# A change to a kernel

A Trainium2 kernel in Tile. Each change is traced through the code before it is run; then its result is given, and at the end why.

## The inputs

From the reference program:

~~~python
D_MODEL = 1024
BATCH = 1
SEQ = 512
DEPTH = 1
GRID_W = 64
CTX_LEN = 256
NA_HEAD_DIM = 64
N_NA_HEADS = (D_MODEL // 2) // NA_HEAD_DIM
NA_WIDTH = N_NA_HEADS * NA_HEAD_DIM
NA_WIN_H = 8
NA_WIN_W = 16
NA_QBLOCK_W = 16
NA_KSPAN_W = NA_QBLOCK_W + NA_WIN_W
ROPE_BASE = 10000.0
HG_DK = 128
HG_DV = 128
N_HG_HEADS = (D_MODEL // 2) // HG_DV
HG_KEY_WIDTH = N_HG_HEADS * HG_DK
HG_WIDTH = N_HG_HEADS * HG_DV
HG_CHUNK = 32
MIX_WIDTH = NA_WIDTH + HG_WIDTH
IN_COLS = 3 * NA_WIDTH + 3 * HG_KEY_WIDTH + 2 * HG_WIDTH
N_EXPERTS = 16
EC_CAPACITY_FACTOR = 2
D_EXPERT = ((8 * D_MODEL // 3 + 63) // 64) * 64
RMS_EPS = 1e-6
kernel_name = 'hybrid_na_hgrn2_ec_diffusion_block'
_drawn_inputs = setup_inputs
def setup_inputs(seed: int = 0) -> dict:
    key = jax.random.key(seed)
    ks = jax.random.split(key, 19)
    nrm = jax.random.normal
    d = D_MODEL
    f32 = jnp.float32
    return {
        'x': nrm(ks[0], (BATCH, SEQ, d), f32),
        'c': nrm(ks[1], (BATCH, d), f32),
        'ctx': nrm(ks[2], (BATCH, CTX_LEN, d), f32),
        'c_ctx': nrm(ks[3], (d,), f32),
        'w_mod': 0.5 * d ** -0.5 * nrm(ks[4], (DEPTH, d, 6 * d), f32),
        'b_mod': 0.01 * nrm(ks[5], (DEPTH, 6 * d), f32),
        'g_pre1': 1.0 + 0.05 * nrm(ks[6], (DEPTH, d), f32),
        'g_post1': 1.0 + 0.05 * nrm(ks[7], (DEPTH, d), f32),
        'g_pre2': 1.0 + 0.05 * nrm(ks[8], (DEPTH, d), f32),
        'g_post2': 1.0 + 0.05 * nrm(ks[9], (DEPTH, d), f32),
        'w_in': d ** -0.5 * nrm(ks[10], (DEPTH, d, IN_COLS), f32),
        'w_out': MIX_WIDTH ** -0.5 * nrm(ks[11], (DEPTH, MIX_WIDTH, d), f32),
        'na_rpb': 0.1 * nrm(ks[12], (DEPTH, N_NA_HEADS, 2 * NA_WIN_H - 1, 2 * NA_WIN_W - 1), f32),
        'hg_lb_logits': 0.5 * nrm(ks[13], (DEPTH + 1, HG_KEY_WIDTH), f32),
        'hg_norm': 1.0 + 0.05 * nrm(ks[14], (DEPTH, HG_DV), f32),
        'w_router': d ** -0.5 * nrm(ks[15], (DEPTH, d, N_EXPERTS), f32),
        'w_gate': d ** -0.5 * nrm(ks[16], (DEPTH, N_EXPERTS, d, D_EXPERT), f32),
        'w_up': d ** -0.5 * nrm(ks[17], (DEPTH, N_EXPERTS, d, D_EXPERT), f32),
        'w_down': D_EXPERT ** -0.5 * nrm(ks[18], (DEPTH, N_EXPERTS, D_EXPERT, d), f32),
    }
def setup_inputs(seed=0):
    import zlib
    import numpy as np
    out = dict(_drawn_inputs(seed))
    spreads = {}
    factors = {'g_post2': 3.807, 'na_rpb': 3.149}
    for name, (base, spread) in spreads.items():
        noise = np.random.default_rng([zlib.crc32(name.encode()), seed]).standard_normal(out[name].shape)
        drawn = base * np.exp(spread * noise) if base else spread * noise
        out[name] = jnp.asarray(drawn.astype(out[name].dtype))
    for name, factor in factors.items():
        out[name] = (out[name] * factor).astype(out[name].dtype)
    return out
~~~

## The kernel

This version passes the check below. Parts that the changes do not touch are left out, as marked.

~~~python
from contextlib import ExitStack
import numpy as np
import concourse.bass as bass
import concourse.tile as tile
from concourse import mybir
from concourse._compat import with_exitstack
F32 = mybir.dt.float32
F32R = mybir.dt.float32r
BF16 = mybir.dt.bfloat16
U32 = mybir.dt.uint32
I32 = mybir.dt.int32
AF = mybir.ActivationFunctionType
OP = mybir.AluOpType
PSUM = bass.MemoryType.PSUM
D = 1024
KT = D // 128
SEQ = 512
CTX = 256
NT = SEQ + CTX
# ... lines 20 to 23 left out
NE = 16
CAP = 64
# ... lines 26 to 28 left out
COLS = {"qn": 0, "kn": 512, "vn": 1024, "qh": 1536, "zf": 2048, "zb": 2560, "ih": 3072, "gh": 3584}
C_ID = 0
C_IOTA = 128
C_WIN = C_IOTA + 64
C_RC = C_WIN + 96
# ... lines 34 to 53 left out
    for v, (j, c0) in enumerate(((0, 0), (1, 8), (3, 32))):
# ... lines 55 to 61 left out
    same = s // CH == k // CH
# ... lines 63 to 78 left out
    return np.stack(m, axis=1).astype(np.float32)
# ... lines 80 to 83 left out
def moe_block(ctx: ExitStack, tc: tile.TileContext, I, out, dbg=None):
    nc = tc.nc
    dbg = dbg or {}
    V, S, G, T = nc.vector, nc.scalar, nc.gpsimd, nc.tensor
    def pool(name, bufs=1, side=None, space=None):
# ... lines 89 to 100 left out
    def big(shape, name, dt=F32):
        return heap.tile(list(shape), dt, name=name, tag="h8", bufs=NSLOT)
# ... lines 103 to 105 left out
    def mmt(shape=(128, 512)):
        return pst(shape, "mm", 2)
    def aux(shape=(128, 512)):
        return pst(shape, "aux", 4)
    def otl(shape=(128, 512)):
        return pst(shape, "o", 2)
    side, side2 = [], []
    def tick(n=1, of=side):
        for _ in range(n):
            while of:
                try:
                    next(of[0])
                    break
                except StopIteration:
                    of.pop(0)
    def slot(n=3):
        tick(n)
        tick(1, side2)
    def drain():
        while side2:
            tick(1, side2)
        while side:
            tick()
    cst_cm, cst = pool("cst", side="left")
    cc = cst.tile([128, C_RC], F32, name="cc")
# ... lines 131 to 133 left out
    ident = cc[:, C_ID:C_ID + 128]
# ... lines 135 to 152 left out
    def rnorm_of(ss0, ss1, rs):
        V.tensor_scalar(rs, ss0, ss1, D * EPS, op0=OP.add, op1=OP.add)
        G.tensor_tensor(rs, rs, pm05[:, 0:1], op=OP.pow)
    def rstd_of(ss, rs, n, of=D):
# ... lines 157 to 175 left out
    raws, wparts = {}, {}
    def load(u):
        if u < len(ulist):
            name, half = ulist[u]
            c0 = COLS[name] + 256 * half
            raws[u] = big((128, KT, 256), "wraw")
            nc.sync.dma_start(raws[u], I["w_in"][c0 // 256])
    def split(u, k0=0, k1=KT):
        if u < len(ulist):
            if k0 == 0:
                wparts[u] = big((128, KT, 256), "whi", F32R), big((128, KT, 256), "wlo", F32R)
            hi, lo = (w[:, k0:k1] for w in wparts[u])
            raw = raws[u][:, k0:k1]
# ... lines 189 to 202 left out
    junk = ep.tile([128, D], F32, name="junk")
    def mean_x(i):
        S.activation(junk, xt[i], AF.Square, accum_out=ss[:, i:i + 1])
# ... lines 206 to 225 left out
    xT = ep.tile([128, KT, NT], F32, name="xT")
# ... lines 227 to 287 left out
    def modulated(s, ks, t0, t1):
        for k in ks:
            x = xT[:, k, t0:t1]
            hi, lo = hT(0, k, t0, t1), hT(1, k, t0, t1)
# ... lines 292 to 383 left out
    def mod_rest(rows):
        for b in range(2):
            part = big((128, 2048), "part")
# ... lines 387 to 418 left out
    at = []
# ... lines 420 to 432 left out
    def hgrn_head(h, fks, q, v):
        X = {}
        for d in range(2):
            X[d] = {}
        for d in range(2):
# ... lines 438 to 445 left out
            V.tensor_tensor_scan(out=bc, data0=one_r, data1=bc, initial=0.0, op0=OP.mult, op1=OP.add)
        yield
        for d in range(2):
            x, bb = X[d], X[d]["bb"]
            x["ee"] = ee = t2k("ee")
            S.activation(ee, bb[:, 0:512], AF.Exp)
            x["kd"] = kd = gp.tile([128, NT], F32, name="kd", bufs=2)
            S.activation(kd[:, 0:512], bb[:, 0:512], AF.Exp, scale=-1.0)
            last = 512 if d else 767
            S.activation(kd[:, 512:768], bb[:, 512:768], AF.Exp, scale=-1.0, bias=bb[:, last:last + 1])
        yield
        for d in range(2):
            x, fk = X[d], fks[d]
            ee, kd = x["ee"], x["kd"]
            x["qx"] = qx = gp.tile([128, 4, 224], F32, name="qx", bufs=2)
# ... lines 461 to 464 left out
            e = gp.tile([128, 4, 4], F32, name="e", bufs=2)
            pre = gp.tile([128, 4, 4], F32, name="pre", bufs=2)
            suf = gp.tile([128, 4, 4], F32, name="suf", bufs=2)
            x["dt"] = dt_ = gp.tile([128, 4], F32, name="dt", bufs=2)
# ... lines 469 to 471 left out
            G.tensor_mul(chunks(ke), chunks(kd[:, 0:512]),
                         e.rearrange("p t i -> p (t i)")[:, :, None].to_broadcast([128, 16, CH]))
            q0v = q0.rearrange("p t (i c) -> p t i c", c=CH)
            i2 = sorted([o[2], o[3]])
            for n, i in enumerate(i2):
                pi = i + 1 if d else i - 1
                G.tensor_mul(qx[:, :, o2 + CH * n:o2 + CH * n + CH], q0v[:, :, i, :],
                             e[:, :, pi, None].to_broadcast([128, 4, CH]))
            n3 = i2.index(o[3])
            G.tensor_mul(qx[:, :, o3:o3 + CH], qx[:, :, o2 + CH * n3:o2 + CH * n3 + CH],
                         e[:, :, o[1], None].to_broadcast([128, 4, CH]))
# ... lines 483 to 487 left out
            G.tensor_mul(chunks(kt), chunks(ke),
                         suf.rearrange("p t i -> p (t i)")[:, :, None].to_broadcast([128, 16, CH]))
# ... lines 490 to 495 left out
            for t in range(4):
                G.tensor_mul(chunks(qt)[:, 4 * t:4 * t + 4], q0v[:, t],
                             pre[:, t, :, None].to_broadcast([128, 4, CH]))
            yield
        order = [[0, 1, 2, 3], [3, 2, 1, 0]]
        for d in range(2):
            x = X[d]
            pA = aux((128, 4, 128))
            for t in range(4):
                T.matmul(pA[:, t], x["kd"][:, t * 128:(t + 1) * 128], x["q0"][:, t], start=True, stop=True)
            V.copy_predicated(at[d], maskf[d][:, None, :].to_broadcast([128, 4, 128]), pA)
            yield
        for d in range(2):
            x = X[d]
            x0 = 0 if d else 32
            groups = ((0, 0, 32), (32, 0, 64), (96, 0, 96)) if d else ((0, 32, 96), (96, 64, 64), (160, 96, 32))
            for t2 in range(2):
                pX = aux((128, 2, 192))
                for i in range(2):
                    t = 2 * t2 + i
                    T.matmul(pX[:, i], x["ke"][:, t * 128:(t + 1) * 128], x["qx"][:, t, x0:x0 + 192],
                             start=True, stop=True)
                for src, dst, n in groups:
                    V.copy_predicated(at[d][:, 2 * t2:2 * t2 + 2, dst:dst + n],
                                      maskx[d][:, None, src:src + n].to_broadcast([128, 2, n]),
                                      pX[:, :, src:src + n])
                yield
        for d in range(2):
            x = X[d]
            pT = aux((128, 3, 128))
            for n, t in enumerate(order[d][:3]):
                T.transpose(pT[:, n], x["kt"][:, t * 128:(t + 1) * 128], ident)
            pT2 = aux((128, 2, 128))
            for t in range(2):
                T.transpose(pT2[:, t], x["kd"][:, 512 + 128 * t:640 + 128 * t], ident)
            x["kT"] = kT = gp.tile([128, 5, 128], F32, name="kT", bufs=1)
            S.activation(kT[:, 0:3], pT, AF.Copy)
            S.activation(kT[:, 3:5], pT2, AF.Copy)
            yield
            pS = aux((128, 4, 128))
            T.matmul(pS[:, 3], kT[:, 3], v[:, 4], start=True, stop=False)
            T.matmul(pS[:, 3], kT[:, 4], v[:, 5], start=False, stop=True)
            for n, t in enumerate(order[d][:3]):
                T.matmul(pS[:, n], kT[:, n], v[:, t], start=True, stop=True)
            x["st"] = st = t2k("st", (128, 4, 128))
            V.tensor_copy(st[:, order[d][0]], pS[:, 3])
            for n in range(3):
                a, b = order[d][n], order[d][n + 1]
                V.scalar_tensor_tensor(st[:, b], st[:, a], x["dt"][:, a:a + 1], pS[:, n], op0=OP.mult, op1=OP.add)
# ... lines 545 to 547 left out
        po = otl((128, 4, 128))
        for t in range(4):
            T.matmul(po[:, t], both[:, t], v[:, t], start=(t == 0), stop=False, skip_group_check=True)
            for d in range(2):
                x = X[d]
                T.matmul(po[:, t], x["qt"][:, t * 128:(t + 1) * 128], x["st"][:, t], start=False, stop=(d == 1),
# ... lines 554 to 556 left out
        so = gp.tile([128, 4], F32, name="so", bufs=2)
        ro = gp.tile([128, 4], F32, name="ro", bufs=2)
        for t in range(4):
            S.activation(y[:, t], po[:, t], AF.Square, accum_out=so[:, t:t + 1])
        rstd_of(so, ro, 4, 128)
        for t in range(4):
            V.scalar_tensor_tensor(y[:, t], po[:, t], ro[:, t:t + 1], gate[:, t, h], op0=OP.mult, op1=OP.mult)
# ... lines 564 to 566 left out
        pY = aux((128, 512))
        for t in range(4):
            T.transpose(pY[:, t * 128:(t + 1) * 128], y[:, t], ident)
# ... lines 570 to 572 left out
    def hgrn_pair(pr, fk, qs, vs):
        S.preload_act_table_set("natural_log_exp_and_others")
        for f in range(2):
            yield from hgrn_head(2 * pr + f, [fk[0][f], fk[1][f]], qs[f], vs[:, :, f * 128:(f + 1) * 128])
    for pr in range(2):
# ... lines 578 to 580 left out
        for f in range(2):
            q = gp.tile([128, 4, 128], F32, name="q", bufs=4)
            p = feat(w, f, 0, 512)
            S.activation(q, p.rearrange("p (t c) -> p t c", t=4), AF.Copy)
            qs.append(q)
# ... lines 586 to 589 left out
        for t2 in range(3):
            p = mmt((128, 2, 256))
# ... lines 592 to 596 left out
        for d in range(2):
            w = begin(u)
            u += 1
            for f in range(2):
                k_ = gp.tile([128, NT], F32, name="fk", bufs=4)
                for t0, t1 in ((0, 512), (512, 768)):
                    p = feat(w, f, t0, t1)
                    S.activation(k_[:, t0:t1], p, AF.Sigmoid)
                    if t0:
                        tick(1)
# ... lines 607 to 609 left out
                V.tensor_scalar(k_, k_, omlb[:, h:h + 1], lb[:, h:h + 1], op0=OP.mult, op1=OP.add)
                fk[d].append(k_)
        side.append(hgrn_pair(pr, fk, qs, vs))
# ... lines 613 to 619 left out
        V.stream_shuffle(t2, src, mask=swap)
# ... lines 621 to 624 left out
    kvc = big((128, 2, 4, 256), "kvc")
    kctx = kvc[:, 0]
    vc = kvc[:, 1].rearrange("p a b -> p (a b)").rearrange("p (t f) -> p t f", t=2)
    for half in range(2):
        w = begin(u)
        u += 1
        for f in range(2):
            hp = 2 * half + f
            p = feat(w, f, 0, 512)
            t1, t2 = rope(p, t2k)
            G.tensor_add(krot[:, hp], t1, t2)
            slot()
            p = feat(w, f, 512, 768)
            S.activation(kctx[:, hp], p, AF.Copy)
            tick(1)
    vd = dram([8, 8, 8, 512], F32, name="vd")
    vnat = big((128, 4, 512), "vnat")
    for half in range(2):
        w = begin(u)
        u += 1
        for t2 in range(3):
            p = mmt((128, 2, 256))
            for i in range(2):
                toks(w, (2 * t2 + i) * 128, p[:, i])
            c = slice(256 * half, 256 * half + 256)
            if t2 < 2:
                V.tensor_copy(vnat[:, 2 * t2:2 * t2 + 2, c], p)
            else:
                S.activation(vc[:, :, c], p, AF.Copy)
            slot()
    for t in range(4):
        for i in range(2):
            nc.sync.dma_start(vd[:, 2 * t + i], vnat[64 * i:64 * i + 64, t])
    vnat = None
    drain()
    gate = None
    close(g_cm)
    k_cm, keep = pool("keep", side="right")
    bef = keep.tile([128, 7, 128], BF16, name="bef")
    nc.gpsimd.dma_start(bef, I["bef"])
    before = [bef[:, 3 - j:7 - j].rearrange("p b c -> p (b c)") for j in range(4)]
    n_cm, np_ = pool("na", side="right")
    ve = big((128, 4, 512), "ve")
    vo = big((128, 3, 512), "vo")
# ... lines 669 to 684 stand in the diff
            for wx, lx in ((0, 0), (1, 0), (0, 1)):
                for k in range(2):
                    T.matmul(p, lhs[lx][:, 2 * k2 + k], w[k2][wx][:, k, n * 512:(n + 1) * 512],
                             start=(m == 0), stop=(m == 11))
                    m += 1
    qb = [big((128, 4, 2, 2, 128), f"qb{i}") for i in range(2)]
    def n2k(name):
# ... lines 692 to 729 stand in the diff
    def att_b(s):
        pT = aux((128, 4, 128))
        for i in range(4):
            T.transpose(pT[:, i], s[:, i * 128:(i + 1) * 128], ident)
        sT = np_.tile([128, 4, 128], F32, name="sT", bufs=4)
        S.activation(sT, pT, AF.Copy)
        return sT
    def att_c(j, hp, sT):
        if hp == 0:
            pos[j] = otl((128, 4, 128))
        for i in range(4):
            vv = vt[j][i] if i < 2 else vc[:, i - 2]
# ... lines 742 to 763 stand in the diff
    att = attention()
    for half in range(2):
        w = begin(u)
        u += 1
        for f in range(2):
            hp = 2 * half + f
            p = feat(w, f, 0, 512)
            qs_ = n2k("qsc")
            S.activation(qs_, p, AF.Copy, scale=-0.125)
            t1, t2 = rope(qs_, n2k)
            a1, a2, a3 = (a.rearrange("p (r j q) -> p r j q", r=8, j=4) for a in (t1, t2, qs_))
            for j in range(4):
                dst = qb[j // 2][:, hp, 0, j % 2].rearrange("p (r q) -> p r q", q=16)
                G.tensor_add(dst, a1[:, :, j], a2[:, :, j])
            for i in range(2):
                dst = qb[i][:, hp, 1].rearrange("p j (r q) -> p r j q", q=16)
                S.activation(dst, a3[:, :, 2 * i:2 * i + 2], AF.Copy)
            if half:
                next(att)
            else:
                for h in (2 * f, 2 * f + 1):
                    S.activation(mhi[:, h], mixh[:, h], AF.Copy)
                    V.tensor_sub(mlo[:, h], mixh[:, h], mhi[:, h].bitcast(F32))
        if half == 0:
            mixh = None
# ... lines 789 to 794 stand in the diff
        for j in range(4):
            for n in range(2):
                p = mmt()
# ... lines 798 to 804 stand in the diff
    wo_na = []
    gx = big((128, 2, D), "gx")
    g1, xr1 = gx[:, 0], gx[:, 1]
    def modrow(v):
        return modd.rearrange("b (v h) c -> (b v) (h c)", v=2)[v:v + 1]
    def gain(t, v):
        nc.sync.dma_start(t, modrow(v).to_broadcast([128, D]))
    gain(g1, 0)
    ssT = keep.tile([128, 2, KT], F32, name="ssT")
    sh2T, s2T = ssT[:, 0], ssT[:, 1]
# ... lines 815 to 833 stand in the diff
        for n in range(2):
            c = slice(n * 512, (n + 1) * 512)
            if hp == 0:
# ... lines 837 to 854 stand in the diff
        S.activation(a, a, AF.Exp, bias=sm[:, 1:2], accum_out=sm[:, 2:3])
        if between:
            between()
        V.reciprocal(sm[:, 3:4], sm[:, 2:3])
# ... lines 859 to 871 stand in the diff
        junk = junk3[:, 0:512]
        for n, c in enumerate(halves):
            p = mmt()
            outproj(p, (nhi, nlo), wo_na, n)
            V.tensor_add(x1[:, c], p, x1[:, c])
            S.activation(junk, x1[:, c], AF.Square, accum_out=sj[:, n:n + 1])
            yield
        for c in halves:
            V.tensor_mul(x1[:, c], x1[:, c], g1[:, c])
        rnorm_of(sj[:, 0:1], sj[:, 1:2], sj[:, 2:3])
        yield
# ... lines 883 to 894 stand in the diff
    s3 = keep.tile([128, 16], F32, name="s3")
    ax3 = np_.tile([128, NE], F32, name="ax3")
    def before_last():
        nc.gpsimd.dma_start(xr3, I["xb"][384:512, :])
        yield
        for n, c in enumerate(halves):
            S.activation(junk3[:, 0:512], xr3[:, c], AF.Square, accum_out=s3[:, 14 + n:15 + n])
        V.tensor_scalar(s3[:, 13:14], s3[:, 14:15], s3[:, 15:16], D * EPS, op0=OP.add, op1=OP.add)
        for pr_ in router(xr3):
            if pr_ is None:
# ... lines 905 to 929 stand in the diff
        G.tensor_tensor(q(7), q(7), pm05[:, 0:1], op=OP.pow)
        a = affs[:, 3]
        V.scalar_tensor_tensor(a, pr_, q(2), ax3, op0=OP.mult, op1=OP.add)
        def rows_of(n):
            c = halves[n]
            V.scalar_tensor_tensor(x1[:, c], x1[:, c], q(2), xr3[:, c], op0=OP.mult, op1=OP.add)
        rows_of(0)
        V.scalar_tensor_tensor(a, a, q(7), cr, op0=OP.mult, op1=OP.add)
# ... lines 938 to 943 stand in the diff
        n = c1 - c0
        full = keep.tile([128, 512], BF16, name="cmp", bufs=1)
        for i, j in enumerate(rows):
            a = affs[:, j, e:e + 1]
            q = 256 * (i % 2) if n == 128 else 0
            junk = full[:, q:q + n]
            V.tensor_scalar(junk, row[:, c0:c1], a, 0.0, op0=OP.is_gt, op1=OP.add,
                            accum_out=rk[:, j, part:part + 1])
            junk = full[:, q + 128:q + 256] if n == 128 else junk
            V.scalar_tensor_tensor(junk, row[:, c0:c1], a, before[j][:, c0:c1], op0=OP.is_equal, op1=OP.mult,
                                   accum_out=rk[:, j, part + 1:part + 2])
    def spread(e, row, j0, j1):
# ... lines 956 to 985 stand in the diff
    gx = g1 = xr1 = x3 = xr3 = junk3 = None
    m_cm, mp = pool("moe", side="right")
    acc = []
    iota = cc[:, C_IOTA:C_IOTA + CAP]
    def one_hot(hot, rk, i, j0=0, j1=4):
        n = j1 - j0
        rt = mp.tile([128, 4], F32, name="rt", bufs=2)
        V.tensor_reduce(rt[:, 0:n], rk[:, j0:j1], axis=mybir.AxisListType.X, op=OP.add)
        V.tensor_tensor(hot[:, j0:j1, i], iota[:, None, :].to_broadcast([128, n, CAP]),
                        rt[:, 0:n, None].to_broadcast([128, n, CAP]), op=OP.is_equal)
        V.tensor_tensor(hot[:, 4 + j0:4 + j1, i], hot[:, j0:j1, i],
                        rsx[:, j0:j1, None].to_broadcast([128, n, CAP]), op=OP.mult)
    def select(e0, out):
        room = big((128, 2048), "room")
        hot = room[:, 0:1024].rearrange("p (j i c) -> p j i c", j=8, i=2)
        xT = room[:, 1024:2048].rearrange("p (k i c) -> p k i c", k=KT, i=2)
        back = mp.tile([128, 512], F32R, name="back", tag="back", bufs=2)
        gt = mp.tile([128, 2], F32, name="gt", bufs=2)
        out.append((xT, back, gt))
        def normed(k, dst, src, on_s=True):
            if on_s:
                S.activation(dst, src, AF.Identity, scale=s2T[:, k:k + 1], bias=sh2T[:, k:k + 1])
            else:
                V.tensor_scalar(dst, src, s2T[:, k:k + 1], sh2T[:, k:k + 1], op0=OP.mult, op1=OP.add)
        def gather():
            for k4 in range(2):
                pX = aux((128, 4, 2, CAP))
                for k in range(4):
                    for j in range(4):
                        T.matmul(pX[:, k], res[j][:, (4 * k4 + k) * 128:(4 * k4 + k + 1) * 128], hot[:, 4 + j],
                                 start=(j == 0), stop=(j == 3))
# ... lines 1017 to 1040 stand in the diff
                row = aux()
                rk = mp.tile([128, 4, 2], F32, name="rk", bufs=2)
                spread(e, row, 0, 4)
                ranks(e, row, rk, range(4), 0, 512, 0)
                one_hot(hot, rk, i)
            yield
# ... lines 1047 to 1053 stand in the diff
        pg = aux((128, 2))
        for j in range(4):
            T.matmul(pg, hot[:, j], affs[:, j, e0:e0 + 2], start=(j == 0), stop=(j == 3))
        V.tensor_copy(gt, pg)
        pT = aux()
        for j in range(4):
            T.transpose(pT[:, j * 128:(j + 1) * 128], hot[:, j].rearrange("p i c -> p (i c)"), ident)
        S.activation(back, pT, AF.Copy)
        if e0 + 2 == NE:
            hot2 = big((128, 4, 2, CAP), "hot2")
            for i in range(2):
                G.tensor_copy(hot2[:, :, i], hot[:, 0:4, 1])
            back2 = big((128, 512), "back2", F32R)
            gt2 = mp.tile([128, 1], F32, name="gt2")
            out.append((xT, back2, gt2))
            yield
            pg = aux((128, 1))
            for j in range(4):
                T.matmul(pg, hot2[:, j], affs[:, j, NE - 1:NE], start=(j == 0), stop=(j == 3))
            V.tensor_copy(gt2, pg)
            pT = aux()
            for j in range(4):
                T.transpose(pT[:, j * 128:(j + 1) * 128], hot2[:, j].rearrange("p i c -> p (i c)"), ident)
            S.activation(back2, pT, AF.Copy)
    cuts = [(c, min(512, DE - c)) for c in range(0, DE, 512)]
    def expert(e, xT, y, i):
        xe = [xT[:, k, i] for k in range(KT)]
        hid = mp.tile([128, 22, CAP], F32, name="hidT", bufs=1)
        def turn(c, n, sl):
            f0 = c // 128
            pT = aux((128, 4, CAP))
            nf = n // 128
            for f in range(nf):
                T.transpose(pT[:, f], sl[:, f * 128:f * 128 + 128], ident[0:64, 0:64])
            V.tensor_copy(hid[:, f0:f0 + nf], pT[:, 0:nf])
        late = None
        for ci, (c, n) in enumerate(cuts):
            ws = [], []
            for k4, m_ in ((0, 0), (0, 1), (1, 0), (1, 1)):
                nm, t = ("w_gate", "w_up")[m_], ws[m_]
                if n < 256:
                    if k4 == 0:
                        w = big((128, KT, n), nm) if e else keep.tile([128, KT, n], F32, name="wk", bufs=2)
                        nc.sync.dma_start(w, I["w_gu2"][e, m_])
                        t += [w[:, 0:4], w[:, 4:8]]
                else:
                    if c == 0 and nm == "w_gate" and e != 1:
                        w = keep.tile([128, 4, 512], F32, name="wk", bufs=2)
                    elif (c, nm, k4) in ((1536, "w_up", 0), (1536, "w_up", 1), (2048, "w_gate", 0)):
                        w = mp.tile([128, 4, 512], F32, name="wx", bufs=3)
                    else:
                        w = big((128, 4, 512), nm)
                    nc.sync.dma_start(w, I["w_gu"][e, ci, m_, k4])
                    t.append(w)
            p = mmt()
            for k in range(KT):
                for g in range(2):
                    T.matmul(p[64 * g:64 * g + 64, 0:n], xe[k], ws[g][k // 4][:, k % 4, 0:n],
                             start=(k == 0), stop=(k == KT - 1))
            if late:
                turn(*late)
            sl = mp.tile([64, 512], F32, name="sl", bufs=1)
# ... lines 1116 to 1120 left out
            tick(3 if e == NE - 1 else 1)
        if e == NE - 1:
            yield from down_last(hid, late, turn)
            return
        pd = otl()
        for f0 in range(0, 22, 2):
            w = big((128, 2, D), "w_down")
            if f0 < 20:
                nc.sync.dma_start(w, I["w_dn"][e, f0 // 2])
            else:
                w = w.rearrange("p k c -> p (k c)")[:, 0:1536]
                nc.sync.dma_start(w, I["w_dn2"][e])
            for f in range(2):
                for g in range(2):
                    if f0 + f == 21:
                        r, ww = slice(64 * g, 64 * g + 64), w[:, 1024:1536]
                    else:
                        r, ww = slice(0, 128), (w[:, f] if f0 < 20 else w)[:, g * 512:(g + 1) * 512]
# ... lines 1139 to 1142 left out
            if f0 % 4 == 2:
                tick()
        yield
        for g in range(2):
            S.activation(y[i * CAP:(i + 1) * CAP, g * 512:(g + 1) * 512], pd[64 * g:64 * g + 64], AF.Copy)
    pieces = [(0, 512), (512, 256), (768, 256)]
    def down_last(hid, late, turn):
        for q, (c0, nc_) in enumerate(pieces):
            pd = otl()
            step = 2048 // nc_
            for f0 in range(0, 20, step):
# ... lines 1154 to 1156 left out
                nc.sync.dma_start(w[:, 0:m + end * nc_ * 3 // 2], I[f"w_dl{q}"][:, f0 * nc_:f1 * nc_ + end * nc_ * 3 // 2])
                ends_ = w[:, m:]
                if f1 == 20 and not end:
                    ends_ = big((128, 2048), "w_down")
                    nc.sync.dma_start(ends_[:, 0:nc_ * 3 // 2], I[f"w_dl{q}"][:, 20 * nc_:20 * nc_ + nc_ * 3 // 2])
                for f in range(f0, f1 if f1 < 20 else 22):
                    g = f % 2
                    if f == 21:
                        for g in range(2):
                            r, h = slice(64 * g, 64 * g + 64), nc_ // 2
# ... lines 1167 to 1170 left out
                if q == 0 and f0 == 4:
                    turn(*late)
                    drain()
                    side.append(preload())
                tick(1 + (q > 0))
            yield pd[:, 0:nc_]
    def parts(dst, src, gate_):
        S.activation(dst[0], src, AF.Copy, scale=gate_)
        V.scalar_tensor_tensor(dst[1], src, gate_, dst[0].bitcast(F32), op0=OP.mult, op1=OP.subtract)
    def add_rows(j, n, back, yn):
        p = mmt()
        for i in range(2):
            T.matmul(p, back[:, j * 128:(j + 1) * 128], yn[i], start=(i == 0), stop=(i == 1))
        return acc[j][:, n * 512:(n + 1) * 512], p
    def scatter(e0, back, gt, y, r=slice(0, 2 * CAP)):
        if not acc:
            acc2 = [big((128, 2, D), f"acc{i}") for i in range(2)]
            acc.extend(acc2[j // 2][:, j % 2] for j in range(4))
        yy = big((128, 2, 2, 512), "yy", F32R)
        for n in range(2):
            for i in range(2):
                q = slice(i * CAP, (i + 1) * CAP)
# ... lines 1193 to 1195 left out
        for j in range(4):
            for n in range(2):
                a, p = add_rows(j, n, back[r], [yy[r, 0, n], yy[r, 1, n]])
# ... lines 1199 to 1205 left out
    for _ in range(2):
        next(s0)
    side.append(s0)
    for e0 in range(0, NE, 2):
        xT, back, gt = sel.pop(0)
        y = mp.tile([128, D], F32, name="y", bufs=1)
        for _ in expert(e0, xT, y, 0):
            pass
        drain()
        if e0 + 2 < NE:
            side.append(select(e0 + 2, sel))
            for _ in expert(e0 + 1, xT, y, 1):
                pass
            drain()
            side.append(scatter(e0, back, gt, y))
    side.append(scatter(NE - 2, back, gt, y, slice(0, CAP)))
    xT2, back2, gt2 = sel.pop(0)
    g2 = big((128, 2, D), "g2")[:, 0]
    gain(g2, 3)
    sums = mp.tile([128, 4, 4], F32, name="sums")
# ... lines 1226 to 1229 left out
    def preload():
        for j in range(4):
            ends.append(aux((128, 256)))
            T.matmul(ends[j], ident, acc[j][:, 768:1024], start=True, stop=False)
            yield
    def totals(q, c):
        for j in range(4):
            p = mmt((128, c.stop - c.start))
# ... lines 1238 to 1241 left out
            S.activation(o[j][:, c], a, AF.Square, accum_out=sums[:, j, q:q + 1])
            G.tensor_mul(a, a, g2[:, c])
            if q:
                V.tensor_scalar(sums[:, j, 3:4], sums[:, j, 0:1], sums[:, j, 1:2], D * EPS, op0=OP.add, op1=OP.add)
            yield
    for q, pd in enumerate(expert(NE - 1, xT, None, 1)):
        if q:
            drain()
        c = slice(pieces[q][0], sum(pieces[q]))
        parts([yl[:, 0, c], yl[:, 1, c]], pd, gt2)
        if q < 2:
            side.append(totals(q, c))
# ... lines 1254 to 1256 left out
    rsl = mp.tile([128, 4], F32, name="rsl")
    for j in range(4):
        S.activation(o[j][:, c], ends[j], AF.Square, accum_out=sums[:, j, 2:3])
# ... lines 1260 to 1263 left out
    a, b, c = slice(0, 512), slice(512, 768), slice(768, 1024)
    for j in range(4):
        r = rsl[:, j:j + 1]
        rows = slice(j * 128, (j + 1) * 128)
        S.activation(o[j][:, b], acc[j][:, b], AF.Copy, scale=r)
        G.tensor_add(o[j][:, b], o[j][:, b], res[j][:, b])
        V.scalar_tensor_tensor(o[j][:, c], ends[j], r, g2[:, c], op0=OP.mult, op1=OP.mult)
        V.scalar_tensor_tensor(o[j][:, a], acc[j][:, a], r, res[j][:, a], op0=OP.mult, op1=OP.add)
        (V if j > 1 else G).tensor_add(o[j][:, c], o[j][:, c], res[j][:, c])
# ... lines 1273 to 1278 left out
def layout(x, c, ctx, c_ctx, w_mod, b_mod, g_pre1, g_post1, g_pre2, g_post2, w_in, w_out, na_rpb,
           hg_lb_logits, hg_norm, w_router, w_gate, w_up, w_down):
    x, ctx = np.asarray(x), np.asarray(ctx)
# ... lines 1282 to 1305 left out
    for q, (c0, n) in enumerate(((0, 512), (512, 256), (768, 256))):
# ... lines 1307 to 1337 left out
~~~

## The check

Each version is built for the chip and then run in the instruction-level simulator with its race detector on. The run must end, and the outputs must be finite and agree with the reference within bounds. A version can fail by a data race, a semaphore race, a deadlock, NaN or inf, wrong values, a read of memory that it has not written, or a refusal by the build. The simulator fills memory that was never written with NaN and refuses most reads of bytes that still belong to an earlier tile. Tile gives a tile its slot at its first write; tiles of one tag take their slots in the order in which the code first writes them, while other ready work may be reordered; a deadlock over slots is found when the kernel is built.

## Change 1, to the kernel above

~~~diff
--- before.py
+++ after.py
@@ -669,16 +669,24 @@
     vblk = vd.rearrange("b r c f -> (b r c) f")
     nc.sync.dma_start(ve, vblk.rearrange("(m p) f -> p m f", p=128))
     nc.sync.dma_start(vo, vblk[64:448].rearrange("(m p) f -> p m f", p=128))
-    def wout(k2):
+    def wout_load(k2):
         raw = big((128, 2, D), "woraw")
         nc.sync.dma_start(raw, I["w_out"][k2])
+        return raw
+    def wout_split(raw, to):
         hi = big((128, 2, D), "wohi", F32R)
         lo = big((128, 2, D), "wolo", F32R)
+        to.append((hi, lo))
         for i in range(8):
             k, c = i // 4, slice(256 * (i % 4), 256 * (i % 4) + 256)
             S.activation(hi[:, k, c], raw[:, k, c], AF.Copy)
             V.tensor_sub(lo[:, k, c], raw[:, k, c], hi[:, k, c].bitcast(F32))
-        return hi, lo
+            yield
+    def wout(k2):
+        to = []
+        for _ in wout_split(wout_load(k2), to):
+            pass
+        return to[0]
     def outproj(p, lhs, w, n):
         m = 0
         for k2 in range(2):
@@ -692,38 +700,45 @@
         return np_.tile([128, 512], F32, name=name, tag="s", bufs=6)
     rpb = np_.tile([128, 8, 272], F32, name="rpb")
     nc.sync.dma_start(rpb, I["rpb"])
-    wr = np_.tile([128, KT, NE], F32, name="wr")
-    nc.sync.dma_start(wr, I["w_router"].rearrange("(k p) e -> p k e", p=128))
+    wr = np_.tile([128, KT, 32], F32, name="wr")
+    G.memset(wr, 0.0)
+    nc.sync.dma_start(wr[:, :, 0:NE], I["w_router"].rearrange("(k p) e -> p k e", p=128))
+    sel4 = np_.tile([128, NE], F32, name="sel4")
+    V.tensor_reduce(sel4, ident.rearrange("p (g c) -> p c g", g=4)[:, 0:NE], axis=mybir.AxisListType.X, op=OP.add)
     biases = [np_.tile([128, 512], F32, name=f"bias{i}") for i in range(2)]
     for b in biases:
         G.memset(b[:, 256:512], 0.0)
     vt = [[ve[:, 0], ve[:, 1]], [vo[:, 0], vo[:, 1]], [vo[:, 1], vo[:, 2]], [ve[:, 2], ve[:, 3]]]
     pos = {}
-    def att_a(j, hp):
-        c0 = (0, 8, 24, 32)[j]
+    def att_bias(j, hp):
         off = (16, 8, 8, 0)[j]
         var = (0, 1, 1, 2)[j]
         win = cc[:, C_WIN + 32 * var:C_WIN + 32 * var + 32]
-        pa = [slice(64 * g, 64 * g + 64) for g in range(2)]
         for g in range(2):
             G.tensor_sub(biases[g][:, 0:256].rearrange("p (b r c) -> p r b c", b=4, r=8),
                          win[:, None, :].to_broadcast([128, 8, 32]).rearrange("p r (b c) -> p r b c", c=8),
                          rpb[:, 2 * hp + g, off:off + 256].rearrange("p (r b c) -> p r b c", r=8, b=4))
+    def att_s(j, hp):
+        c0 = (0, 8, 24, 32)[j]
+        pa = [slice(64 * g, 64 * g + 64) for g in range(2)]
         p = [aux(), aux()]
         kw = krot[:, hp].rearrange("p (r b c) -> p b r c", r=8, b=8)[:, c0 // 8:c0 // 8 + 4]
         for g in range(2):
             T.matmul(p[g][:, 0:256], qb[j // 2][pa[g], hp, 0, j % 2], kw[pa[g]], start=True, stop=True)
         for g in range(2):
             T.matmul(p[g][:, 256:512], qb[j // 2][pa[g], hp, 1, j % 2], kctx[pa[g], hp], start=True, stop=True)
+        return p
+    def att_m(p):
         r = []
         for g in range(2):
             s = n2k("s")
             mn = np_.tile([128, 4], F32, name="mn", bufs=8)
             V.tensor_tensor_reduce(out=s, in0=p[g], in1=biases[g], op0=OP.add, op1=OP.min, scale=1.0, scalar=3e38,
                                    accum_out=mn[:, 1:2])
-            S.activation(s, s, AF.Exp, scale=-1.0, bias=mn[:, 1:2], accum_out=mn[:, 2:3])
             r.append((s, mn))
         return r
+    def att_e(s, mn):
+        S.activation(s, s, AF.Exp, scale=-1.0, bias=mn[:, 1:2], accum_out=mn[:, 2:3])
     def att_n(s, mn):
         V.reciprocal(mn[:, 3:4], mn[:, 2:3])
         V.tensor_scalar(s, s, mn[:, 3:4], None, op0=OP.mult)
@@ -742,22 +757,26 @@
             for g in range(2):
                 T.matmul(pos[j][64 * g:64 * g + 64, hp], vv[:, hp * 128 + g * 64:hp * 128 + g * 64 + 64], sT[g][:, i],
                          start=(i == 0), stop=(i == 3))
+    units = [(j, hp) for j in range(4) for hp in range(4)]
     def attention():
-        units = [(j, hp) for j in range(4) for hp in range(4)]
         A, B = {}, {}
         for n in range(len(units) + 3):
             if n < len(units):
-                A[n] = att_a(*units[n])
+                att_bias(*units[n])
+                p = att_s(*units[n])
+            if n >= 3:
+                att_c(*units[n - 3], B.pop(n - 3))
             if 0 <= n - 1 < len(units):
                 for a in A[n - 1]:
                     att_n(*a)
+            if n < len(units):
+                A[n] = att_m(p)
             if 0 <= n - 2 < len(units):
                 B[n - 2] = [att_b(a[0]) for a in A.pop(n - 2)]
-            if n >= 3:
-                j, hp = units[n - 3]
-                att_c(j, hp, B.pop(n - 3))
-                done(j, hp)
-            yield
+            if n < len(units):
+                for a in A[n]:
+                    att_e(*a)
+            yield n
     mhi = big((128, HG, 4, 128), "mhi", F32R)
     mlo = big((128, HG, 4, 128), "mlo", F32R)
     wo = []
@@ -789,6 +808,7 @@
             wo.append(wout(2))
     tab = rc = rsn = None
     wo.append(wout(3))
+    ctx.enter_context(tc.manual_schedule())
     res2 = [big((128, 2, D), f"res{i}") for i in range(2)]
     res = [res2[j // 2][:, j % 2] for j in range(4)]
     def out_state(mhi, mlo, wo):
@@ -798,7 +818,7 @@
                 outproj(p, (mhi[:, :, j], mlo[:, :, j]), wo, n)
                 S.activation(res[j][:, n * 512:(n + 1) * 512], p, AF.Copy)
                 yield
-    side.append(out_state(mhi, mlo, wo))
+    state_part = out_state(mhi, mlo, wo)
     mhi = mlo = wo = None
     affs = keep.tile([128, 4, NE], F32, name="affs")
     rsx = keep.tile([128, 4], F32, name="rsx")
@@ -815,19 +835,33 @@
     for i in range(2):
         nc.sync.dma_start(ssT[:, i], modrow(1 + i)[0].rearrange("(k p) -> p k", p=128))
     cr = keep.tile([128, NE], F32, name="cr")
+    def products(x):
+        pl = aux((128, 128))
+        for k in range(KT):
+            g = 32 * (k % 4)
+            T.matmul(pl[g:g + 32], wr[:, k], x(k), start=(k < 4), stop=(k >= 4), tile_position=(0, g))
+        lg = np_.tile([128, 128], F32, name="lg", bufs=1)
+        V.tensor_copy(lg, pl)
+        yield
+        pr_ = aux((128, NE))
+        T.matmul(pr_, lg, sel4, start=True, stop=True)
+        yield pr_
     def shift_logits():
-        pr_ = aux((128, NE))
-        for k in range(KT):
-            T.matmul(pr_, sh2T[:, k:k + 1].to_broadcast([128, 128]), wr[:, k], start=(k == 0), stop=(k == KT - 1))
+        for pr_ in products(lambda k: sh2T[:, k:k + 1].to_broadcast([128, 128])):
+            if pr_ is None:
+                yield
         V.tensor_copy(cr, pr_)
-        V.tensor_tensor(wr, wr, s2T[:, :, None].to_broadcast([128, KT, NE]), op=OP.mult)
+        V.tensor_tensor(wr[:, :, 0:NE], wr[:, :, 0:NE], s2T[:, :, None].to_broadcast([128, KT, NE]), op=OP.mult)
         yield
     x3 = big((128, 2, D), "x3")
     xr3, junk3 = x3[:, 0], x3[:, 1]
     early = {}
+    def parts_of_heads():
+        nhl = big((128, 2, 4, 128), "nhl", F32R)
+        return nhl[:, 0], nhl[:, 1]
     def project(j, hp):
         if hp == 0:
-            early[j] = ([np_.tile([128, 4, 128], F32R, name=nm, bufs=1) for nm in ("nhi", "nlo")], [mmt(), mmt()])
+            early[j] = (parts_of_heads(), [mmt(), mmt()])
         (nhi, nlo), p = early[j]
         S.activation(nhi[:, hp], pos[j][:, hp], AF.Copy)
         V.tensor_sub(nlo[:, hp], pos[j][:, hp], nhi[:, hp].bitcast(F32))
@@ -837,18 +871,15 @@
                 T.matmul(p[n], ident, res[j][:, c], start=True, stop=False)
             for m, (wx, a) in enumerate(((0, nhi), (1, nhi), (0, nlo))):
                 T.matmul(p[n], a[:, hp], wo_na[hp // 2][wx][:, hp % 2, c], start=False, stop=(hp == 3 and m == 2))
-    def router(x, evac=S):
+    def router(x):
         hT2 = np_.tile([128, KT, 128], F32, name="hT2", bufs=1)
         for k4 in range(2):
             pT = aux((128, 4, 128))
             for i in range(4):
                 T.transpose(pT[:, i], x[:, (4 * k4 + i) * 128:(4 * k4 + i + 1) * 128], ident)
             S.activation(hT2[:, 4 * k4:4 * k4 + 4], pT, AF.Copy)
-            yield
-        pr_ = aux((128, NE))
-        for k in range(KT):
-            T.matmul(pr_, hT2[:, k], wr[:, k], start=(k == 0), stop=(k == KT - 1))
-        yield pr_
+        yield
+        yield from products(lambda k: hT2[:, k])
     def soft(j, sm, between=None):
         a = affs[:, j]
         V.tensor_reduce(sm[:, 1:2], a, axis=mybir.AxisListType.X, op=OP.max, negate=True)
@@ -859,13 +890,10 @@
         V.tensor_scalar(a, a, sm[:, 3:4], None, op0=OP.mult)
     halves = [slice(n * 512, (n + 1) * 512) for n in range(2)]
     def finish(j):
-        nhi = np_.tile([128, 4, 128], F32R, name="nhi", bufs=1)
-        nlo = np_.tile([128, 4, 128], F32R, name="nlo", bufs=1)
+        nhi, nlo = parts_of_heads()
         S.activation(nhi, pos[j], AF.Copy)
         V.tensor_sub(nlo, pos[j], nhi.bitcast(F32))
         nc.gpsimd.dma_start(xr1, I["xb"][j * 128:(j + 1) * 128, :])
-        if not wo_na:
-            wo_na.extend([wout(0), wout(1)])
         yield
         x1 = res[j]
         sj = np_.tile([128, 8], F32, name="sj", bufs=2)
@@ -883,12 +911,11 @@
         for n, c in enumerate(halves):
             V.scalar_tensor_tensor(x1[:, c], x1[:, c], sj[:, 2:3], xr1[:, c], op0=OP.mult, op1=OP.add)
             S.activation(junk, x1[:, c], AF.Square, accum_out=sj[:, 3 + n:4 + n])
-            if n:
-                rnorm_of(sj[:, 3:4], sj[:, 4:5], rsx[:, j:j + 1])
-            yield
+        yield
         for pr_ in router(x1):
             if pr_ is None:
                 yield
+        rnorm_of(sj[:, 3:4], sj[:, 4:5], rsx[:, j:j + 1])
         V.scalar_tensor_tensor(affs[:, j], pr_, rsx[:, j:j + 1], cr, op0=OP.mult, op1=OP.add)
         soft(j, np_.tile([128, 4], F32, name="sm", bufs=2))
         yield
@@ -905,25 +932,30 @@
                 yield
         V.tensor_copy(ax3, pr_)
         yield
-    def finish_last():
+    def warm(n):
+        p = otl((128, 256))
+        for i in range(n):
+            T.matmul(p, ident, cc[:, 0:256], start=True, stop=True)
+    def finish_last(between):
         p = early[3][1]
         x1 = res[3]
         junk, junkv = (junk3[:, c] for c in halves)
         q = lambda n: s3[:, n:n + 1]
+        warm(2)
         for n, c in enumerate(halves):
             S.activation(junk, p[n], AF.Square, accum_out=q(n))
             V.tensor_mul(x1[:, c], p[n], g1[:, c])
-        products = router(x1)
-        next(products)
-        next(products)
-        c = halves[0]
-        V.scalar_tensor_tensor(junkv, x1[:, c], 2.0, xr3[:, c], op0=OP.mult, op1=OP.mult, accum_out=q(3))
-        S.activation(junk, x1[:, c], AF.Square, accum_out=q(5))
-        rnorm_of(q(0), q(1), q(2))
-        c = halves[1]
-        V.scalar_tensor_tensor(junkv, x1[:, c], 2.0, xr3[:, c], op0=OP.mult, op1=OP.mult, accum_out=q(4))
-        V.scalar_tensor_tensor(junkv, x1[:, c], 1.0, x1[:, c], op0=OP.mult, op1=OP.mult, accum_out=q(6))
-        pr_ = next(products)
+        logits = router(x1)
+        next(logits)
+        warm(2)
+        for n, c in enumerate(halves):
+            V.scalar_tensor_tensor(junkv, x1[:, c], 2.0, xr3[:, c], op0=OP.mult, op1=OP.mult, accum_out=q(3 + n))
+            S.activation(junk, x1[:, c], AF.Square, accum_out=q(5 + n))
+            if n == 0:
+                rnorm_of(q(0), q(1), q(2))
+        between()
+        next(logits)
+        pr_ = next(logits)
         V.tensor_scalar(q(7), q(5), q(6), q(2), op0=OP.add, op1=OP.mult)
         V.tensor_scalar(q(7), q(7), q(3), q(4), op0=OP.add, op1=OP.add)
         V.tensor_scalar(q(7), q(7), q(2), q(13), op0=OP.mult, op1=OP.add)
@@ -938,6 +970,7 @@
         soft(3, np_.tile([128, 4], F32, name="sm", bufs=2), lambda: rows_of(1))
         for n, c in enumerate(halves):
             S.activation(junk, x1[:, c], AF.Square, accum_out=q(8 + n))
+        warm(8)
     def last_factor():
         rnorm_of(s3[:, 8:9], s3[:, 9:10], rsx[:, 3:4])
     def ranks(e, row, rk, rows, c0, c1, part):
@@ -956,30 +989,45 @@
         for j in range(j0, j1):
             T.transpose(row[:, j * 128:(j + 1) * 128], affs[:, j, e:e + 1].to_broadcast([128, 128]), ident)
     first = {}
-    def ranks_first(part):
-        if part == 0:
-            first["row"] = otl()
-            first["rk"] = keep.tile([128, 4, 4], F32, name="rk4")
-            spread(0, first["row"], 0, 3)
-        else:
-            ranks(0, first["row"], first["rk"], range(3), 0, 384, 0)
-        yield
-    def done(j, hp):
-        if j == 3 and hp > 1:
-            for i in range(0 if hp == 2 else hp, hp + 1):
-                project(j, i)
-        if hp == 3 and j < 3:
-            side.append(finish(j))
-            if j == 1:
-                side.append(before_last())
-            if j == 2:
-                side.extend([ranks_first(0), ranks_first(1)])
-    side.append(shift_logits())
-    for n, _ in enumerate(att):
-        tick(2 if n < 6 else 3)
-    ctx.enter_context(tc.manual_schedule())
-    drain()
-    finish_last()
+    def ranks_first():
+        first["row"] = row = otl()
+        first["rk"] = rk = keep.tile([128, 4, 6], F32, name="rk4")
+        G.memset(rk, 0.0)
+        spread(0, row, 0, 2)
+        ranks(0, row, rk, range(2), 0, 256, 0)
+        yield
+        spread(0, row, 2, 3)
+        ranks(0, row, rk, range(2), 256, 384, 2)
+        yield
+        ranks(0, row, rk, [2], 0, 384, 0)
+        yield
+    def na_weights():
+        raws = [wout_load(k2) for k2 in range(2)]
+        yield
+        for raw in raws:
+            for n, _ in enumerate(wout_split(raw, wo_na)):
+                if n % 4 == 3:
+                    yield
+    na_w, shift, last3, rank1 = na_weights(), shift_logits(), before_last(), ranks_first()
+    fin = [finish(j) for j in range(3)]
+    st = state_part
+    plan = {
+        2: [st, st, na_w], 3: [st, st], 4: [st, shift], 5: [st, shift], 6: [st], 7: [st, na_w],
+        8: [na_w, na_w, fin[0]], 9: [na_w, fin[0]], 10: [fin[0], fin[0]], 11: [fin[0], fin[1], last3],
+        12: [fin[0], fin[1]], 13: [fin[0], fin[1], fin[1], last3], 14: [fin[0], fin[1], last3, fin[2]],
+        15: [fin[2], fin[2], fin[1], last3], 16: [fin[2], fin[1], 0], 17: [fin[2], fin[1], 1],
+        18: [fin[2], fin[2], rank1, 2],
+    }
+    for n in att:
+        for a in plan[n]:
+            if isinstance(a, int):
+                project(3, a)
+            else:
+                next(a, None)
+    project(3, 3)
+    next(fin[2], None)
+    next(rank1)
+    finish_last(lambda: next(rank1))
     if "aff" in dbg:
         nc.gpsimd.dma_start(dbg["aff"].rearrange("(t p) e -> p t e", p=128), affs)
     close(n_cm)
@@ -1017,24 +1065,31 @@
                 for k in range(4):
                     normed(4 * k4 + k, xT[:, 4 * k4 + k], pX[:, k])
                 yield
-        def gather_one(i):
-            for k2 in range(4):
-                pX = aux((128, 2, CAP))
-                for k in range(2):
-                    for j in range(4):
-                        T.matmul(pX[:, k], res[j][:, (2 * k2 + k) * 128:(2 * k2 + k + 1) * 128], hot[:, 4 + j, i],
-                                 start=(j == 0), stop=(j == 3))
-                for k in range(2):
-                    normed(2 * k2 + k, xT[:, 2 * k2 + k, i], pX[:, k], k == 0)
+        def gather_one(i, pG, js):
+            for j in js:
+                for g in range(2):
+                    T.matmul(pG[64 * g:64 * g + 64], hot[:, 4 + j, i], res[j][:, g * 512:(g + 1) * 512],
+                             start=(j == 0), stop=(j == 3))
+            if js[-1] < 3:
+                return
+            xg = mp.tile([128, 512], F32, name="xg", tag="back", bufs=2)
+            S.activation(xg, pG, AF.Copy)
+            pX = aux((128, 4, 2, CAP))
+            for k in range(4):
+                T.transpose(pX[:, k].rearrange("p g c -> p (g c)"), xg[:, k * 128:(k + 1) * 128], ident)
+            for k in range(KT):
+                normed(k, xT[:, k, i], pX[:, k % 4, k // 4], k % 2 == 0)
         for i in range(2):
             e = e0 + i
             if e == 0:
                 row, rk = first["row"], first["rk"]
                 spread(e, row, 3, 4)
                 ranks(e, row, rk, [3], 0, 384, 0)
-                ranks(e, row, rk, range(3), 384, 512, 2)
+                ranks(e, row, rk, range(3), 384, 512, 4)
                 one_hot(hot, rk, i, 0, 3)
-                ranks(e, row, rk, [3], 384, 512, 2)
+                pG = aux()
+                gather_one(i, pG, [0, 1, 2])
+                ranks(e, row, rk, [3], 384, 512, 4)
                 last_factor()
                 one_hot(hot, rk, i, 3, 4)
             else:
@@ -1047,7 +1102,10 @@
             if e0 == 0:
                 for _ in range(2 * i):
                     yield
-                gather_one(i)
+                if i:
+                    gather_one(i, aux(), [0, 1, 2, 3])
+                else:
+                    gather_one(i, pG, [3])
                 yield
         if e0:
             yield from gather()
~~~

### Trace

1. The diff in order.
- `wout` is cut into `wout_load` and the generator `wout_split` (heap tag h8: woraw, wohi, wolo).
- `wr` becomes [128, 8, 32], zeroed, with its DMA into columns 0:16; `sel4` [128, 16] is new.
- `att_a` is cut into `att_bias`, `att_s`, `att_m`, `att_e`; `attention` is reordered and yields `n`.
- `manual_schedule` opens before `res2`; `out_state` is stepped by a plan.
- `products` (aux banks, `lg` with bufs=1) serves `shift_logits` and `router`.
- nhi and nlo move to the heap tile `nhl`.
- `finish`, `finish_last`, `warm` (otl) and `ranks_first` (rk4 of width 6) change; `plan` replaces the ticks.
- `gather_one` gathers token rows into pG, then transposes through xg, tag "back".

2. `sel4` and `wr`. `ident.rearrange("p (g c) -> p c g", g=4)[:, 0:NE]` reduced over g gives sel4[p,c] = 1 where p mod 32 = c, c < 16. `G.memset(wr, 0.0)` writes columns 16:32 before the DMA fills 0:16, so no NaN column reaches the matmul. The scaling by s2T touches only 0:NE. All bytes have a writer.

3. `products`. For k=0, g=0: out pl[0:32], lhsT [128,32], rhs [128,128], start. k=3: pl[96:128], start. k=4: pl[0:32], stop. k=7: pl[96:128], stop. Do four open groups in one bank clear each other? The Trainium skill's PSUM page states that first_mm clears the bank only on the quadrants written, and each group here owns one quadrant. All 128 rows are written, 16 of each 32 being zero. lg.T @ sel4 then gives [128 tokens, 16], summing the four row groups: the right logits. Row tile 0 is common to all, so no collision of different row tiles arises.

4. Attention indices. `next(att)` runs twice in half 1 (f=0,1), giving n=0 and n=1; the plan starts at 2 and the last n is 16+3-1=18, so all keys exist. At n=3: s and mn of unit 3 are written, unit 2 is normalised, unit 1 is transposed, unit 0's sT is used. Tag s holds units n, n-1, n-2: six tiles for six slots, unit n-3 having been read by `att_b` at n-1. sT: `att_c` pops n-3 before `att_b` makes two more, within four. mn fits within its eight. `att_s` holds two aux banks until `att_m`; with no other aux user inside, four suffice.

5. pos and otl (2 banks). pos[0] is complete at n=6, pos[1] at 10, pos[2] at 14, pos[3] at 18. fin[0] first reads at 8, fin[1] at 11, fin[2] at 14. pos[2] is first written at n=11, after pos[0]'s read at 8; pos[3] at 15, after pos[1]'s read at 11. At 18 `row` takes pos[2]'s bank, released at 14. Projects 0,1,2 at 16,17,18 read heads finished at 15,16,17, and project 3 follows 18. `warm` then takes the bank of pos[3], never row's; each warm tile is used alone.

6. `finish` yields eight times: start, two projections, gain, residual, transposes, products, softmax. fin[0]: 8, 9, 10, 10, 11, 12, 13, 14. fin[1]: 11, 12, 13, 13, 14, 15, 16, 17. fin[2]: 14, 15, 15, 16, 17, 18, 18, after. Does xr1 get overwritten early? At 11 fin[0]'s fifth step reads it before fin[1]'s DMA in the list; at 14 fin[1]'s fifth step comes before fin[2]'s start. Tile orders the DMA after those reads.

7. hT2 and lg, one buffer each. fin[0]: hT2 at 12, lg at 13, logits at 14. last3: hT2 at 13 after fin[0]'s products, lg at 14 after fin[0]'s logits, ax3 at 15. fin[1]: hT2 at 15 after last3's read at 14, lg at 16, end at 17. fin[2]: 18, 18, after. No tile waits for a reader issued later. sj (two): fin[2]'s first write is at 15, fin[0]'s last read at 14. `rnorm_of` still precedes the use of rsx.

8. mm banks. out_state's eight steps fall at 2,2,3,3,4,5,6,7. fin[2]'s projections end at 15, and project(3,0) takes both banks at 16 until `finish_last`. Nobody asks for mm between. shift runs at 4 and 5, so cr and the scaled wr exist before the first router at 12. res for j=0..3 is written by n=7, and fin[0]'s projection is at 9.

9. Weights. na_w has five steps: load at 2; raw 0 at 7 and 8; raw 1 at 8 and 9. In list order fin[0]'s projection at 9 follows the fifth, by which all eight pieces of each half are written. Heap slots by last access: at n=2, krot, kvc, ve, vo, qb (2), res (2), mhi, mlo, wo (4), gx, two raws = 17. At n=9: 6+2+1+1+4+x3+nhl = 16. NSLOT stands on a line left out, so 17 is not checkable. Generators left suspended keep Python references to raws, mhi and wo; ve, vo, qb and wo_na were likewise never cleared, but whether a handle delays release is not printed. This stays the main risk, for a slot deadlock.

10. Ranks. rank1 steps: at 18, rows 0,1 on columns 0:256, part 0, with affs 0 and 1 final at 14 and 17. After fin[2]: column block 2, rows 0,1 on 256:384, part 2. In `between`: row 2 on 0:384. In `select`: row 3 on 0:384, all rows 384:512 in part 4. Parts 2,3 of rows 2 and 3 are zero by `G.memset(rk, 0.0)`. Every column is counted once, and the sum over six is the rank.

11. `finish_last`: the first next(logits) gives transposes, the second products, the third pr_. q(3..6) are all written before q(7). ACT's q(6) replaces the Vector one with the same value.

12. `gather_one`. hot[:, 4+j, i] is [128,64], moving operand 512 wide, output pG[64g:64g+64]: one bank, disjoint quadrants. Js 0..2 run before row 3's one-hot; j=3 closes the group. xg row 64g+c, columns 128k..; its transpose puts feature tile k+4g at pX[:, k, g], and the read `pX[:, k % 4, k // 4]` matches. Tag "back": xg0, xg1, then back take slots at first write, two live at most. Space: np_ loses 4 KiB and gains about 1.1 KiB, so no growth.

13. The riskiest new access is the single-buffer lg/hT2 chain across interleaved generators, closed by the plan's order at 13 to 15. The remaining doubt is heap slots around n=2. The forecast is a pass.

Verdict before the run: it passes the check (chance of passing: 80 in 100).

### Result

The version passed the check. It also gave the right result on a Trainium2 chip.

## Why change 1 passed

A near version deadlocked:

~~~text
DeadlockException: Deadlock detected!
Tile hT2_4180 (needed by I-4186, InstActivation from kernel.py::880) is waiting for a slot of tag 'hT2' (without tag= or offset=, a tile's tag is its name) of pool 'na' (bufs=1); all of that tag's slots are held by hT2_4089.
If the tiles on a line above must be live at the same time, raise bufs= for their tag or give some of them another tag.
  line 1389, in kernel: with tile.TileContext(nc) as tc:
~~~

From that version to this one:

~~~diff
--- before.py
+++ after.py
@@ -1015,6 +1015,6 @@
         2: [st, st, na_w], 3: [st, st], 4: [st, shift], 5: [st, shift], 6: [st], 7: [st, na_w],
         8: [na_w, na_w, fin[0]], 9: [na_w, fin[0]], 10: [fin[0], fin[0]], 11: [fin[0], fin[1], last3],
-        12: [fin[0], fin[1]], 13: [fin[0], fin[1], fin[1]], 14: [fin[0], fin[1], last3, fin[2]],
-        15: [fin[2], fin[2], fin[1]], 16: [fin[2], fin[1], last3, 0], 17: [fin[2], fin[1], last3, 1],
+        12: [fin[0], fin[1]], 13: [fin[0], fin[1], fin[1], last3], 14: [fin[0], fin[1], last3, fin[2]],
+        15: [fin[2], fin[2], fin[1], last3], 16: [fin[2], fin[1], 0], 17: [fin[2], fin[1], 1],
         18: [fin[2], fin[2], rank1, 2],
     }
~~~

The tightest place is the one-slot tile `hT2` in `router`, shared by interleaved generators. `router` writes it in one step and reads it in the next, through `products(lambda k: hT2[:, k])`. The `plan` must place each reader before the next writer.

In the passing plan, `fin[0]` writes `hT2` at 12 and reads it at 13. `last3` writes it later in 13, behind `fin[0]`, and reads it at 14. `fin[1]` writes at 15 and reads at 16; `fin[2]` does both at 18. The other one-slot tile, `lg`, follows in step: `fin[0]` 13 to 14, `last3` 14 to 15, `fin[1]` 16 to 17.

The near version gave `last3` the entries 11, 14, 16 and 17. It wrote `hT2` at 14 and read it only at 16, yet `fin[1]` had to write its own at 15. Under `manual_schedule` that write waits for a slot whose reader is issued behind it. The message names tag `hT2`, `bufs=1` and a waiting `InstActivation`, which fits the copy `S.activation(hT2[:, 4 * k4:4 * k4 + 4], pT, AF.Copy)`. Likely `hT2_4180` is `fin[1]`'s tile and `hT2_4089` is `last3`'s.

The slot rule comes from the message; the order comes from the code.

The trace in hindsight. The forecast was right. Step 7 decided it: it placed the writes and reads of `hT2` and `lg` by `fin` and `last3` by plan entry, and step 13 named that chain as the riskiest access. The step recounts agree: eight for each `finish`, five for `na_w`, eight for `out_state`. The heap counts of step 9 are too high. At n=2 the second `res` tile has no slot yet, because `out_state` first writes `res[2]` in its fifth step, at 4; the tiles listed there make 16 at n=2 and reach 17 only at 4. At n=9 the first `qb` tile is past its last access, since `att_s` reads `qb[0]` for units 0 to 7 only, so by last access the list gives at most 15, not 16. Neither error touches the verdict. Step 9 rested on the omitted `NSLOT` line; the clean build shows that neither the heap slots nor the handles kept by suspended generators caused a deadlock. The chip's right result also supports the four quadrant groups of step 3.

To carry over. When generators that share a `bufs=1` tile are stepped by a fixed plan, list each one's write and last read by plan entry, and check that no other generator's first write of that tag falls between them.
